# A change to a kernel

A Trainium2 kernel in raw Bass. Each change is traced through the code before it is run; then its result is given, and at the end why.

## The inputs

From the reference program:

~~~python
D_MODEL = 1024
BATCH = 1
SEQ = 256
DEPTH = 1
RET_HEADS = 4
RET_QK_DIM = 128
RET_V_DIM = 256
RET_CHUNK = 128
RET_QK_W = RET_HEADS * RET_QK_DIM
RET_V_W = RET_HEADS * RET_V_DIM
NA_HEADS = 8
NA_HEAD_DIM = 64
NA_W = NA_HEADS * NA_HEAD_DIM
GRID_W = 64
NA_WIN_ROWS = 8
NA_WIN_COLS = 16
NA_Q_BLOCK_COLS = 16
NA_K_BLOCK_COLS = 32
NA_REL_ROWS = 2 * NA_WIN_ROWS - 1
NA_REL_COLS = 2 * NA_WIN_COLS - 1
D_FF = 2816
RMS_EPS = 1e-6
ROPE_BASE = 10000.0
NEG_INF = -1e30
MIX_SPLITS = (RET_QK_W, RET_QK_W, RET_V_W, RET_V_W, NA_W, NA_W, NA_W, D_MODEL, D_MODEL)
MIX_IN_W = sum(MIX_SPLITS)
DEPTH_2 = 2
N_MIXERS = 2
N_MOBA_LAYERS = (DEPTH_2 + 1) // 2
N_DIFF_LAYERS = DEPTH_2 // 2
MOBA_HEAD_DIM = 64
MOBA_HEADS = D_MODEL // MOBA_HEAD_DIM
MOBA_BLOCK = 256
MOBA_TOPK = 3
MOBA_Q_CHUNK = 16
DIFF_HEAD_DIM = 64
DIFF_HEADS = D_MODEL // (2 * DIFF_HEAD_DIM)
DIFF_Q_BLOCK = 128
D_FF_2 = 4 * D_MODEL
ROPE_THETA = 500000.0
MOBA_ROT = MOBA_HEAD_DIM // 4
LN_EPS = 1e-5
def setup_inputs(seed=0):
    out = dict(first_inputs(seed))
    for name, value in second_inputs(seed + 1).items():
        if name != "x":
            out[name + "_2"] = value
    return out
def setup_inputs(seed=0):
    import zlib
    import numpy as np
    out = dict(_drawn_inputs(seed))
    spreads = {}
    factors = {'na_rel_bias': 8.0,
     'ffn2_post_norm': 3.357,
     'diff_lam_q1_2': 5.783,
     'diff_lam_k1_2': 4.168,
     'diff_lam_k2_2': 3.695,
     'diff_subln_g_2': 8.0}
    for name, (base, spread) in spreads.items():
        noise = np.random.default_rng([zlib.crc32(name.encode()), seed]).standard_normal(out[name].shape)
        drawn = base * np.exp(spread * noise) if base else spread * noise
        out[name] = __import__('jax').numpy.asarray(drawn.astype(out[name].dtype))
    for name, factor in factors.items():
        out[name] = (out[name] * factor).astype(out[name].dtype)
    return out
~~~

## The kernel

This version passes the check below. Parts that the changes do not touch are left out, as marked.

~~~python
from contextlib import ExitStack
import math
import numpy as np
import concourse.bass as bass
from concourse import mybir
ALU = mybir.AluOpType
ACT = mybir.ActivationFunctionType
AX = mybir.AxisListType
F32 = mybir.dt.float32
F32R = mybir.dt.float32r
U32 = mybir.dt.uint32
I32 = mybir.dt.int32
P = 128
# ... lines 14 to 17 left out
BANK = 512
# ... lines 19 to 27 left out
UNIT = 2048
RING = 6
AHEAD = 4
# ... lines 31 to 69 left out
BY_UNIT = (S_MIX, S_MOBA, S_DIFF)
ROOTED = (S_MOBA, S_MLP1, S_DIFF, S_MLP2)
PARTS_BEFORE = {S_FFN1: 0, S_MIX: 3, S_FFN2: 5, S_MOBA: 8, S_MLP1: 10, S_DIFF: 13, S_MLP2: 15}
OUT_BANK = {S_FFN1: 0, S_MIX: 4, S_FFN2: 0, S_MOBA: 4, S_MLP1: 0, S_DIFF: 4, S_MLP2: 0}
def quarter_bank(b, t, h):
# ... lines 75 to 80 stand in the diff
    return quarter(b, t, h) if b else 2 * h + t + 1
def by_pairs(b, t, h):
    return h == 0 and (1 <= b and t == 0 or b > S_MOBA)
def pair_no(b, t):
    return b if b <= S_MOBA else 2 * b + t - S_MOBA - 1
def quarter_buffer(b, t, h):
    return h if b else t
C_F1, C_MIX, C_F2, C_C, C_LNG, C_LNB = 0, 8, 16, 24, 32, 64
# ... lines 89 to 105 left out
def ring_slot(u):
    return u % RING
def landed(u):
    return 32 * (u // RING + 1)
class Steps:
    def __init__(self, sem):
        self.sem, self.n = sem, 0
    def inc(self, ins):
        ins.then_inc(self.sem, 1)
        self.n += 1
    def wait(self, eng):
        eng.wait_ge(self.sem, self.n)
def two_blocks_kernel(nc, d, out):
    with ExitStack() as ctx:
        def sb(name, shape, dt=F32):
            return ctx.enter_context(nc.sbuf_tensor(name, shape, dt))
        def sem(name):
            return ctx.enter_context(nc.semaphore(name))
# ... lines 124 to 126 left out
        w_raw = sb("w_raw", [P, RING, UNIT])
        lo_w = at("lo_w", [P, RING, UNIT], w_base)
        hi_w = sb("hi_w", [P, RING, UNIT], F32R)
        x = sb("x", [P, NT, D])
        xT_both = sb("xT", [P, KD, 2, SEQ], F32R)
        xT_hi, xT_lo = xT_both[:, :, 0, :], xT_both[:, :, 1, :]
# ... lines 133 to 147 left out
        vec_cols = sb("vec_cols", [P, 96])
# ... lines 149 to 175 left out
        ps = ctx.enter_context(nc.psum_tensor("ps", [P, 8 * BANK], F32))
        def bank(b, n=1):
            return ps[:, b * BANK:(b + n) * BANK]
        def part(off, n, t=None):
# ... lines 180 to 224 left out
        ada_mlp = part(4096, 2 * UNIT)
# ... lines 226 to 228 left out
        w_landed = [sem(f"w_landed{i}") for i in range(RING)]
        w_hi, w_lo, w_used = sem("w_hi"), sem("w_lo"), sem("w_used")
# ... lines 231 to 238 left out
        xT_done, xT_out, xT_lo_done = sem("xT_done"), sem("xT_out"), sem("xT_lo_done")
# ... lines 240 to 248 left out
        mod_landed = [sem("mod_landed0"), sem("mod_landed1")]
        mod_step = sem("mod_step")
        piece_done, mod_sums = sem("piece_done"), sem("mod_sums")
        vec_step, pool_step = sem("vec_step"), sem("pool_step")
# ... lines 253 to 259 stand in the diff
        exponent_done, decay_done = sem("exponent_done"), sem("decay_done")
        ret_s, ret_p, ret_y, ret_sq, ret_out = (sem("ret_" + n) for n in ("scores", "probs", "sums", "squares", "out"))
        gate_rg, gated, half_merged, merged = sem("gate_rg"), sem("gated"), sem("half_merged"), sem("merged")
        rel_zero, rel_in, rel_out, bias_in, bias_done = (
            sem(n) for n in ("rel_zero", "rel_in", "rel_out", "bias_in", "bias_done"))
# ... lines 265 to 281 left out
        def out_part(s, t, n):
            return bank(OUT_BANK[s] + 2 * t + n)
        def tile(t):
            return slice(t * P, (t + 1) * P)
        def half_cols(h):
            return slice(h * BANK, (h + 1) * BANK)
        @block.sync
        def _(sp):
# ... lines 290 to 292 left out
            def unit(u, src, k):
                slot_free(u)
                dst = w_raw[:, ring_slot(u), :].rearrange("p (k n) -> p k n", k=k)
                sp.dma_start(dst, src).then_inc(w_landed[ring_slot(u)], 32)
            def swiglu_in(u, w, i, half):
                slot_free(u)
                dst = w_raw[:, ring_slot(u), :].rearrange("p (k g f) -> p k g f", k=4, g=2)
                for g in range(2):
                    src = w[:, 4 * half:4 * half + 4, g, i * FF_B:(i + 1) * FF_B]
                    sp.dma_start(dst[:, :, g, :], src).then_inc(w_landed[ring_slot(u)], 16)
            def swiglu(u0, w_in, w_out):
                w_in = w_in.rearrange("(k p) (g f) -> p k g f", p=P, g=2)
                w_out = w_out.rearrange("(b k p) n -> p b k n", p=P, k=2)
                def out_unit(u, i):
                    slot_free(u)
                    dst = w_raw[:, ring_slot(u), :].rearrange("p (k n) -> p k n", k=2)
                    src = w_out[:, i:i + 1, :, :].rearrange("p b k n -> p (b k) n")
                    sp.dma_start(dst, src).then_inc(w_landed[ring_slot(u)], 32)
# ... lines 311 to 359 left out
            def first_half(w, half):
                dst = w_raw[:, 0, :].rearrange("p (k g f) -> p k g f", k=4, g=2)
                w = w.rearrange("(k p) (g f) -> p k g f", p=P, g=2)
                for g in range(2):
                    sp.dma_start(dst[:, 2 * half:2 * half + 2, g, :], w[:, 2 * half:2 * half + 2, g, 0:FF_B])\
                        .then_inc(w_landed[0] if half else first_landed, 16)
# ... lines 366 to 400 left out
        def _(pe):
            def low_ready(u):
                pe.wait_ge(w_lo, u + 1)
# ... lines 404 to 407 left out
            def in_unit(u, lhs, c0, banks, first, last, ch=None, part=False, tiles=range(NT)):
                low_ready(u)
                rhi = hi_w[:, ring_slot(u), :].rearrange("p (k n) -> p k n", k=4)
                rlo = lo_w[:, ring_slot(u), :].rearrange("p (k n) -> p k n", k=4)
                for t in tiles:
                    for k in range(4):
                        c = c0 + k
                        if t == 0 and ch is not None:
                            pe.wait_ge(ch_lo, ch + c + 1)
                        mm = three(bank(banks[t]), lhs[0][:, c, tile(t)], lhs[1][:, c, tile(t)], rhi[:, k, :],
                                   rlo[:, k, :], first and k == 0, last and k == 3)
# ... lines 419 to 422 left out
            def down_part(u, h, c0, t, n, first, last):
                rhi = hi_w[:, ring_slot(u), :].rearrange("p (k n) -> p k n", k=2)
                rlo = lo_w[:, ring_slot(u), :].rearrange("p (k n) -> p k n", k=2)
                for k in range(2):
                    mm = three(bank(2 * t + n), h[0][:, h[2] + c0 + k, tile(t)], h[1][:, h[2] + c0 + k, tile(t)],
                               rhi[:, k, half_cols(n)], rlo[:, k, half_cols(n)], first and k == 0, last and k == 1)
                return mm
            def down_unit(u, h, c0, first):
                low_ready(u)
                for t in range(NT):
                    for n in range(2):
                        mm = down_part(u, h, c0, t, n, first, False)
                mm.then_inc(w_used, 1)
            def down_tail(s, units, last_T, src, lo_done=hidT_lo):
                (u, h, c0, b), rest = units[0], units[1:]
                low_ready(u)
                pe.wait_ge(lo_done, b + 1)
                for n in range(2):
                    down_part(u, h, c0, 0, n, False, False)
# ... lines 442 to 446 left out
                for (u, h, c0, b), n in order:
                    low_ready(u)
                    pe.wait_ge(lo_done, b + 1)
                    mm = down_part(u, h, c0, 0, n, False, u == units[-1][0])
                    if u == units[-1][0]:
                        mm.then_inc(part_done, 1)
                for u, h, c0, b in units:
                    mm = down_part(u, h, c0, 1, 0, False, u == units[-1][0])
                mm.then_inc(part_done, 1)
                for i, (u, h, c0, b) in enumerate(units):
                    down_part(u, h, c0, 1, 1, False, u == units[-1][0]).then_inc(w_used, 1)
# ... lines 458 to 461 left out
            def x_quarter_T(b, t, h, src):
                if b == 0:
                    pe.wait_ge(ld_x[t], 16)
                elif b - 1 in RMS_STAGES:
                    pe.wait_ge(x_quarter, quarter(b - 1, t, h))
# ... lines 467 to 478 stand in the diff
                    pe.wait_ge(xT_lo_pair, pair_no(b, t))
                elif u == 0 and t == 0:
                    pe.wait_ge(first_x, 1)
                else:
                    pe.wait_ge(xT_lo_done, entry_quarter(b, t, half))
# ... lines 484 to 491 stand in the diff
                    if by_pairs(b, t, half) and k == 2:
                        pe.wait_ge(xT_lo_done, entry_quarter(b, t, half))
                    mm = three(bank(4 + 2 * block + t), xT_hi[:, 4 * half + k, tile(t)], xT_lo[:, 4 * half + k, tile(t)],
                               rhi[:, k, :], rlo[:, k, :], half == 0 and k == 0, half == 1 and k == 3)
# ... lines 496 to 523 left out
            def quadrant_sums(first, n, b):
                pe.wait_ge(piece_done, first + n)
                pe.matmul(ps[:, b * BANK:b * BANK + 16 * n], quad[:, :], piece_sums[:, 16 * first:16 * (first + n)],
# ... lines 527 to 532 left out
            xT = (xT_hi, xT_lo)
# ... lines 534 to 562 left out
            def mlp(s, u0, b0, t0):
                def up_turned(j):
# ... lines 565 to 569 left out
                    low_ready(u)
                    whi = hi_w[:, ring_slot(u), :].rearrange("p (k f) -> p k f", k=KD)
                    wlo = lo_w[:, ring_slot(u), :].rearrange("p (k f) -> p k f", k=KD)
                    for f in range(2):
                        dst, cols = bank(pair + f), slice(f * P, (f + 1) * P)
                        for k in range(KD):
                            both = xT_both[:, k, :, :].rearrange("p s n -> p (s n)")
                            if k > 0:
                                pe.matmul(dst[:, 0:SEQ], wlo[:, k, cols], xT_hi[:, k, :], start=False, stop=False)
                            mm = pe.matmul(dst, whi[:, k, cols], both, start=k == 0, stop=k == KD - 1)
                            if k == 0:
                                pe.matmul(dst[:, 0:SEQ], wlo[:, k, cols], xT_hi[:, k, :], start=False, stop=False)
# ... lines 582 to 609 left out
            def idle_products(n):
                for _ in range(n):
                    pe.matmul(ps[:, 3 * BANK:3 * BANK + SEQ], piece_acc[:, 0, 0:P], piece_acc[:, 0, SEQ:2 * SEQ],
                              start=True, stop=True)
            pe.wait_ge(still_zero, 1)
            idle_products(6)
            pe.wait_ge(ld_ident, 16)
            pe.wait_ge(ld_vec, VEC_LOADS)
            pe.transpose(ps[:, 2 * BANK:2 * BANK + 32], vec_rows[0:32, :], ident[0:32, 0:32]).then_inc(vecT, 1)
            x_quarter_T(0, 0, 0, x)
# ... lines 620 to 625 stand in the diff
            swiglu(S_FFN1, U_FFN1, B_FFN1, None)
            entry(U_MIX, S_MIX, x)
            def ret_scores(h):
                pe.wait_ge(headT_out, 3)
                if h >= 2:
# ... lines 631 to 649 left out
            def na_scores_of(pair):
# ... lines 651 to 654 left out
                for e in range(2):
                    row = slice(NA_D * e, NA_D * e + NA_D)
# ... lines 657 to 736 left out
            def attention(s, u0, pb, hb, ab, ch_o, diff):
# ... lines 738 to 744 left out
                def scores(c):
# ... lines 746 to 748 left out
                    for e in range(2):
                        row = slice(HD * e, HD * e + HD)
# ... lines 751 to 864 left out
        def _(act):
            def split_hi(u):
                if u >= N_UNITS:
                    return
                act.wait_ge(w_landed[ring_slot(u)], landed(u))
                act.activation(hi_w[:, ring_slot(u), :], w_raw[:, ring_slot(u), :], ACT.Copy).then_inc(w_hi, 1)
            def chunk_his(first, n, off, dst, dst0, scale=None):
                for k in range(n):
                    act.wait_ge(chunksT, first + (k | 1) + 1 - (CH_RET + KD if first >= CH_DIFF_O else CH_RET))
                    src = ps[:, off(k):off(k) + SEQ]
                    act.activation(dst[:, dst0 + k, :], src, ACT.Copy,
                                   scale=1.0 if scale is None else scale[:, k:k + 1]).then_inc(ch_act, 1)
            def quarter_out(b, t, h, scale, offset=None):
                n = entry_quarter(b, t, h)
                act.wait_ge(xT_done, n)
                if n > 2:
                    act.wait_ge(xT_lo_done, n - 2)
# ... lines 882 to 891 left out
                ins.then_inc(xT_out, 1)
# ... lines 893 to 895 left out
            def normalise(s, t):
                act.wait_ge(shift_done, 2 * (s - S_MOBA) + t + 1)
                for h in range(2):
                    z = zt[:, t, half_cols(h)]
                    act.activation(z, z, ACT.Identity, scale=rstd[:, t:t + 1], bias=shift[:, t:t + 1])\
# ... lines 901 to 908 left out
            def after_rms(s, next_unit, scale, offset=None):
# ... lines 910 to 912 left out
                split_hi(next_unit + 2)
                out_squares(s, 1, 0)
                quarter_out(b, 0, 0, scale, offset)
                quarter_out(b, 0, 1, scale, offset)
# ... lines 917 to 919 left out
                quarter_out(b, 1, 0, scale, offset)
                quarter_out(b, 1, 1, scale, offset)
                if offset is None:
                    x_squares(s, 1)
                split_hi(next_unit + 3)
            def after_ln(s, next_unit):
                b = s + 1
                scale, offset = aff_a[:, b - S_MOBA, :], aff_b[:, b - S_MOBA, :]
                root_of(s, 0)
                normalise(s, 0)
                quarter_out(b, 0, 0, scale, offset)
                quarter_out(b, 0, 1, scale, offset)
                root_of(s, 1)
                normalise(s, 1)
                quarter_out(b, 1, 0, scale, offset)
                quarter_out(b, 1, 1, scale, offset)
                split_hi(next_unit + 3)
            def small_vectors():
                act.wait_ge(small_in, 2)
                act.activation(dk[:, 1, :], dk[:, 0, :], ACT.Exp, scale=-1.0).then_inc(small_exp, 1)
                act.activation(lam[:, 2:4], lam[:, 0:2], ACT.Exp).then_inc(small_exp, 1)
            def swiglu(u0, b0, n, between=None):
                def activation(b, i):
                    act.wait_ge(w_used, u0 + 2 if i == 0 else u0 + 3 * i + 1 + (i == N_FF - 1) * -1)
                    if i >= 1:
                        act.wait_ge(hid_done, b)
                    for t in range(NT):
                        pair = 4 + 2 * (i % 2)
                        ins = act.activation(act_s[:, t, 0:FF_B], ps[:, (pair + t) * BANK:(pair + t) * BANK + FF_B],
                                             ACT.Silu, scale=rstd_x[:, t:t + 1])
                    ins.then_inc(act_done, 1)
                def hidden_hi(b, i):
                    act.wait_ge(hidT, b + 1)
                    off = (4 + 2 * (i % 2)) * BANK
                    hi, _, c0 = ffn_hT[i % 3]
                    act.activation(hi[:, c0:c0 + 2, :], ps[:, off:off + 2 * SEQ].rearrange("p (c n) -> p c n", c=2),
                                   ACT.Copy).then_inc(hidT_hi, 1)
                if u0 == U_FFN1:
                    act.wait_ge(rstd_x_done, n)
                    activation(b0, 0)
                    split_hi(u0 + LEAD + 1)
                else:
                    split_hi(u0 + LEAD + 1)
# ... lines 963 to 965 left out
                for i in range(N_FF - 2):
                    u, b = u0 + 2 + 3 * i, b0 + i
                    split_hi(u + LEAD)
                    hidden_hi(b, i)
                    split_hi(u + LEAD + 1)
                    activation(b + 1, i + 1)
                    split_hi(u + LEAD + 2)
# ... lines 973 to 975 left out
                split_hi(next_unit - 1)
# ... lines 977 to 979 left out
                split_hi(next_unit)
                split_hi(next_unit + 1)
            def mlp(u0, b0, t0):
                def activation(b, i):
                    act.wait_ge(w_used, u0 + 2 if i == 0 else u0 + 4 * i)
                    if i >= 1:
                        act.wait_ge(hid_done, b)
                    pair = 4 + 2 * (i % 2)
                    act.activation(act_s, bank(pair, 2).rearrange("p (t n) -> p t n", t=NT), ACT.Relu)\
                       .then_inc(act_done, 1)
                def hidden_hi(b, i):
                    act.wait_ge(hidT, b + 1)
                    pair = 4 + 2 * (i % 2)
                    hi, _, c0 = mlp_hT[i % 2]
                    act.activation(hi[:, c0:c0 + 4, :], bank(pair, 2).rearrange("p (c n) -> p c n", c=4),
                                   ACT.Copy).then_inc(hidT_hi, 1)
                def low_part(j):
# ... lines 997 to 999 left out
                    pair = bank(4 + 2 * (j % 2), 2).rearrange("p (f s n) -> p f s n", f=2, s=2)
                    act.activation(turned_lo, pair[:, :, 1, :], ACT.Copy).then_inc(up_low, 1)
                def turned_hi(j):
                    act.wait_ge(up_sq, t0 + j + 1)
                    hi, _, c0 = turned_hT[j % 4]
                    act.activation(hi[:, c0:c0 + 2, :], turned_sq, ACT.Copy).then_inc(turned_hi_done, 1)
                split_hi(u0 + 4)
                activation(b0, 0)
                split_hi(u0 + 5)
                hidden_hi(b0, 0)
                split_hi(u0 + 6)
                activation(b0 + 1, 1)
                for u in range(7, 10):
                    split_hi(u0 + u)
                hidden_hi(b0 + 1, 1)
                for j in range(N_TURN - 1):
                    low_part(j)
                    split_hi(u0 + 10 + 2 * j)
                    turned_hi(j)
                    if j < N_TURN - 2:
                        split_hi(u0 + 11 + 2 * j)
                low_part(N_TURN - 1)
                split_hi(u0 + 31)
                turned_hi(N_TURN - 1)
                split_hi(u0 + 32)
                if u0 == U_MLP1:
                    split_hi(u0 + 33)
                    split_hi(u0 + 34)
            def vector(dst, src):
                act.dma_start(dst, src).then_inc(ld_vec, 16)
            for col, name in ((C_F1, "ffn1_pre_norm"), (C_MIX, "mix_pre_norm"), (C_F2, "ffn2_pre_norm"), (C_C, "c_2")):
                vector(vec_rows[col:col + KD, :], d[name].rearrange("o (k p) -> (o k) p", p=P))
# ... lines 1032 to 1050 stand in the diff
            def mix_out(b):
                name, j = MIX_BLOCKS[b]
                act.wait_ge(w_used, U_MIX + 2 * b + 2)
                if b == 0:
                    act.wait_ge(rstd_x_done, 2)
# ... lines 1056 to 1063 left out
                func = {"rg": ACT.Silu, "gr": ACT.Sigmoid, "gn": ACT.Sigmoid}.get(name, ACT.Copy)
                col = slice(j * BANK, (j + 1) * BANK)
                for t in range(NT):
# ... lines 1067 to 1069 left out
                    ins = act.activation(dst, bank(4 + 2 * (b % 2) + t), func, scale=rstd_x[:, t:t + 1])
                ins.then_inc(proj_out, 1)
            u = U_MIX
            for slot in range(2 * N_MIX):
                if slot % 2 == 0 and slot >= 2:
                    mix_out(slot // 2 - 1)
                if 0 <= slot - 17 < NA_H:
# ... lines 1077 to 1080 left out
                    act.activation(na_probsT[h % 2], bank(2), ACT.Copy).then_inc(at_p, 1)
# ... lines 1082 to 1096 left out
                if 0 <= slot - 15 < NA_H:
# ... lines 1098 to 1101 left out
                    for t in range(NT):
                        ins = act.activation(na_probs[h % 2][:, t * SEQ:(t + 1) * SEQ], na_scores[:, t * SEQ:(t + 1) * SEQ],
                                             ACT.Exp, scale=-1.0, bias=top[:, 0, 0, t:t + 1],
                                             accum_out=total[:, h % 2, t:t + 1])
                    ins.then_inc(at_e, 1)
                if 0 <= slot - 19 < NA_H and slot % 2 == 1:
                    pair = (slot - 19) // 2
                    act.wait_ge(at_o, 2 * pair + 2)
                    act.activation(hT_hi[:, pair, :], ps[:, 3 * BANK:3 * BANK + SEQ], ACT.Copy).then_inc(ch_act, 1)
                split_hi(u + slot + AHEAD)
            mix_out(N_MIX - 1)
            chunk_his(CH_RET, KD, lambda k: k * SEQ, xT_hi, 0)
            for slot in range(2 * N_MIX, 2 * N_MIX + 5):
                split_hi(u + slot + AHEAD)
            chunk_his(CH_MERGED, 4, lambda k: 6 * BANK + k * SEQ, hT_hi, 0)
            for slot in range(2 * N_MIX + 5, 2 * N_MIX + 7):
                split_hi(u + slot + AHEAD)
            chunk_his(CH_MERGED + 4, 4, lambda k: k * SEQ, xT_hi, 4)
            split_hi(U_FFN2 + 1)
            after_rms(S_MIX, U_FFN2, vec_cols[:, C_F2:C_F2 + KD])
            swiglu(U_FFN2, B_FFN2, 3)
            after_rms(S_FFN2, U_MOBA, aff_a[:, 0, :], aff_b[:, 0, :])
            def attention(u0, pb, hb, ab, ch_o, diff):
                def project_out(b):
# ... lines 1126 to 1130 left out
                    for t in range(NT):
                        dst = v2[:, t, j * BANK:(j + 1) * BANK] if name == "v" else stage2[n % 2][:, t, :]
                        ins = act.activation(dst, bank(4 + 2 * (b % 2) + t), ACT.Copy)
                    ins.then_inc(proj_out, 1)
                def weights_out(c):
# ... lines 1136 to 1139 left out
                    act.activation(dst[:, 0:n], ps[:, 2 * BANK:2 * BANK + n], ACT.Copy).then_inc(at_p, 1)
                def exps(c):
# ... lines 1142 to 1146 left out
                    for e in range(2):
                        for t, cols in enumerate([slice(0, P), slice(P, 3 * P)]):
                            pr = probs[c % 2][:, e * 3 * P:(e + 1) * 3 * P][:, cols]
                            ins = act.activation(pr, pr, ACT.Exp, scale=-1.0, bias=top[:, c % 2, e, t:t + 1],
# ... lines 1151 to 1161 left out
                def modulation_rows(n):
                    act.wait_ge(mod_T, n + 1)
                    rows, off = (32, 3 * BANK + SEQ) if n else (64, 3 * BANK)
                    act.activation(mod_rows[0:rows, :], ps[0:rows, off:off + P], ACT.Copy).then_inc(mod_row, 1)
                def norm_root_of(n):
                    act.wait_ge(norm_in, n + 1)
                    act.activation(head_root[:, n, :], head_sq[:, 2 * n:2 * n + 2, :].rearrange("p c t -> p (c t)"),
                                   ACT.Sqrt, scale=1.0 / P).then_inc(norm_root, 1)
                def pair_his(n):
                    base = PAIR_BANK[n] * BANK
                    chunk_his(ch_o + 2 * n, 2, lambda k: base + k * SEQ, xT_hi, 2 * n)
                def output_hi(c):
                    act.wait_ge(at_o, ab + c + 1)
                    act.activation((hT_hi if c < 4 else xT_hi)[:, c, :], ps[:, 3 * BANK + SEQ:4 * BANK], ACT.Copy)\
                       .then_inc(ch_act, 1)
                def last_heads_out():
                    act.wait_ge(headT, hb + 4)
                    act.wait_ge(headT_out, hb + 3)
                    act.activation(k2T[1], bank(0, 2).rearrange("p (c n) -> p c n", c=4), ACT.Copy).then_inc(headT_out, 1)
# ... lines 1181 to 1256 left out
            act.activation(z, z, ACT.Identity, scale=rstd[:, 0:1], bias=shift[:, 0:1]).then_inc(side_normed, 1)
            root_of(S_MLP2, 1)
        @block.vector
        def _(vec):
            steps = Steps(vec_step)
            def then(ins):
                steps.inc(ins)
                steps.wait(vec)
            def split_lo(u):
                if u >= N_UNITS:
                    return
                vec.wait_ge(w_hi, u + 1)
                vec.tensor_tensor(lo_w[:, ring_slot(u), :], w_raw[:, ring_slot(u), :], hi_w[:, ring_slot(u), :].bitcast(F32),
                                  ALU.subtract).then_inc(w_lo, 1)
            def split_lo_half(u, h):
                cols = slice(h * UNIT // 2, (h + 1) * UNIT // 2)
                vec.wait_ge(w_hi, u + 1)
                ins = vec.tensor_tensor(lo_w[:, ring_slot(u), cols], w_raw[:, ring_slot(u), cols],
# ... lines 1275 to 1277 left out
                else:
                    steps.wait(vec)
                    ins.then_inc(w_lo, 1)
            def chunk_los(first, n, off, hi, lo, dst0, scale=None):
                for k in range(n):
                    vec.wait_ge(ch_act, first + (k | 1) + 1)
                    src = ps[:, off(k):off(k) + SEQ]
                    h = hi[:, dst0 + k, :].bitcast(F32)
                    if scale is None:
                        ins = vec.tensor_tensor(lo[:, dst0 + k, :], src, h, ALU.subtract)
                    else:
                        ins = vec.scalar_tensor_tensor(out=lo[:, dst0 + k, :], in0=src, scalar=scale[:, k:k + 1],
                                                       in1=h, op0=ALU.mult, op1=ALU.subtract)
                    ins.then_inc(ch_lo, 1)
            def quarter_split(b, t, h):
                src = quarter_f32[quarter_buffer(b, t, h)].rearrange("p (c n) -> p c n", c=4)
                hi, lo = xT_hi[:, 4 * h:4 * h + 4, tile(t)], xT_lo[:, 4 * h:4 * h + 4, tile(t)]
                if by_pairs(b, t, h):
# ... lines 1296 to 1299 left out
                    hi, lo, src = hi[:, 2:4, :], lo[:, 2:4, :], src[:, 2:4, :]
                vec.wait_ge(xT_out, entry_quarter(b, t, h))
                then(vec.tensor_copy(hi, src))
                vec.tensor_tensor(lo, src, hi.bitcast(F32), ALU.subtract).then_inc(xT_lo_done, 1)
# ... lines 1304 to 1327 left out
            def x_factor(n):
                vec.wait_ge(xsq_done, NT * n)
                rsqrt(rstd_x[:, :], sq_x[:, :], NT, 1.0 / D, RMS_EPS)
                vec.engine_nop().then_inc(rstd_x_done, 1)
# ... lines 1332 to 1337 left out
            def rms_finish(s, t):
                first, v = newton[:, 0, 3:4], newton[:, 1, 3:4]
# ... lines 1340 to 1369 left out
            def ln_moments(t, h):
                z = zt[:, t, half_cols(h)]
                steps.wait(vec)
# ... lines 1373 to 1375 left out
            def ln_variance(s, t):
                steps.wait(vec)
# ... lines 1378 to 1389 left out
            def ln_finish(t):
                v = newton[:, 0, 3:4]
                steps.wait(vec)
# ... lines 1393 to 1422 left out
            def finish():
# ... lines 1424 to 1427 left out
                def shifted(t, h):
                    steps.wait(vec)
# ... lines 1430 to 1442 left out
            def hidden_lo(b, i, chunks, h):
                hi, lo, c0 = h
                vec.wait_ge(hidT_hi, b + 1)
                src = ps[:, (4 + 2 * (i % 2)) * BANK:(4 + 2 * (i % 2)) * BANK + chunks * SEQ]
                vec.tensor_tensor(lo[:, c0:c0 + chunks, :], src.rearrange("p (c n) -> p c n", c=chunks),
                                  hi[:, c0:c0 + chunks, :].bitcast(F32), ALU.subtract).then_inc(hidT_lo, 1)
            def piece_half(p, half, buf):
                vec.wait_ge(mod_landed[half], 16 * p + 16)
                acc = piece_acc[:, 0, :]
                for k in range(4):
# ... lines 1453 to 1458 left out
                    else:
                        vec.wait_ge(mod_step, KD * p + c)
                        ins = vec.scalar_tensor_tensor(out=acc, in0=row, scalar=c_act[:, c:c + 1], in1=acc,
# ... lines 1462 to 1468 left out
            def mod_columns(n, b, c0, cols):
                vec.wait_ge(mod_sums, n)
                for g in range(4):
                    rows = slice(32 * g, 32 * g + 32)
                    src = ps[rows, b * BANK:b * BANK + 4 * cols].rearrange("p (c g) -> p c g", g=4)[:, :, g]
                    ins = vec.tensor_tensor(mod_cols[rows, c0:c0 + cols], src, adab_cols[rows, c0:c0 + cols], ALU.add)
                then(ins)
            def swiglu(u0, b0, first, p0, n_pieces, between=None, sums=None):
                def product(b, i):
# ... lines 1478 to 1480 left out
                    for t in range(NT):
                        off = (4 + 2 * (i % 2) + t) * BANK + FF_B
                        ins = vec.scalar_tensor_tensor(out=hid[:, t, 0:FF_B], in0=ps[:, off:off + FF_B],
# ... lines 1484 to 1492 left out
                for i in range(N_FF - 2):
                    u, b = u0 + 2 + 3 * i, b0 + i
                    piece = p0 + i - first if 0 <= i - first < n_pieces else None
# ... lines 1496 to 1523 left out
            def mlp(u0, b0, t0, s_before, p0=None):
# ... lines 1525 to 1529 left out
                def turned_square(j):
                    pair = bank(4 + 2 * (j % 2), 2).rearrange("p (f s n) -> p f s n", f=2, s=2)
# ... lines 1532 to 1536 left out
                def turned_low(j):
                    hi, lo, c0 = turned_hT[j % 4]
                    vec.wait_ge(turned_hi_done, t0 + j + 1)
                    vec.tensor_tensor(lo[:, c0:c0 + 2, :], turned_sq, hi[:, c0:c0 + 2, :].bitcast(F32), ALU.subtract)\
# ... lines 1541 to 1588 left out
            def mod_affine(j):
                layer, g = (0, 3) if j == 1 else (1, 3 * (j - 2))
                mods = mod_cols[:, :].rearrange("p (l g k) -> p l g k", l=2, g=6)
                ln_g = vec_cols[:, C_LNG:C_LNG + 4 * KD].rearrange("p (j k) -> p j k", k=KD)
                ln_b = vec_cols[:, C_LNB:C_LNB + 4 * KD].rearrange("p (j k) -> p j k", k=KD)
# ... lines 1594 to 1596 left out
            def later_vectors():
                vec.wait_ge(vecT, 2)
                vec.tensor_copy(vec_cols[:, C_LNG:C_LNG + 64], ps[:, 2 * BANK:2 * BANK + 64])
                vec.tensor_copy(adab_cols[:, :], ps[:, 2 * BANK + P:2 * BANK + P + 96]).then_inc(vec_out, 1)
            def small_vectors():
# ... lines 1602 to 1622 left out
                then(vec.tensor_tensor(lam[:, 0:1], lam[:, 3:4], lam[:, 2:3], ALU.subtract))
                then(vec.tensor_scalar(lam[:, 0:1], lam[:, 0:1], -LAMBDA_INIT, None, ALU.add))
                then(vec.tensor_scalar(subln[:, :], subln[:, :], 1.0 - LAMBDA_INIT, None, ALU.mult))
            vec.memset(piece_acc[:, 0, :], 0.0).then_inc(still_zero, 1)
            vec.memset(table_in[:, :], 0.0).then_inc(table_zero, 1)
# ... lines 1628 to 1663 stand in the diff
            vec.wait_ge(ld_tab, 16 * 3)
            for slot in range(2 * N_MIX):
                if 0 <= slot - 15 < NA_H:
                    h = slot - 15
                    vec.wait_ge(at_s, h + 1)
# ... lines 1669 to 1673 left out
                    then(vec.scalar_tensor_tensor(out=na_scores, in0=bank(h % 2), scalar=-NA_D ** -0.5,
                                                  in1=bias[h % 2].rearrange("p t n -> p (t n)"),
                                                  op0=ALU.mult, op1=ALU.subtract))
# ... lines 1677 to 1688 left out
                if slot in (2, 4):
# ... lines 1690 to 1693 left out
                    for t in range(NT):
# ... lines 1695 to 1702 left out
                        vec.tensor_tensor(a, tm[0], tm[1], ALU.subtract)
                        ins = vec.tensor_tensor(b, tm[2], tm[3], ALU.add)
# ... lines 1705 to 1707 left out
                if slot in (4, 6, 8, 10):
                    n = slot // 2 - 2
                    vec.wait_ge(headT, n + 1)
                    vec.tensor_copy([qT, kT, nqT, nkT][n], bank(2 * (n % 2), 2).rearrange("p (c n) -> p c n", c=4))\
                       .then_inc(headT_out, 1)
                if 0 <= slot - 9 < RET_H:
# ... lines 1714 to 1718 left out
                    vec.scalar_tensor_tensor(out=ret_probs[h % 2], in0=bank(h % 2), scalar=RET_DK ** -0.5,
# ... lines 1720 to 1736 left out
                if slot in (16, 18):
# ... lines 1738 to 1740 left out
                    col = slice(j * BANK, (j + 1) * BANK)
                    vec.tensor_tensor(y_nat[:, :, col], y_nat[:, :, col], silu_rg[j], ALU.mult).then_inc(gated, 1)
                if 0 <= slot - 19 < NA_H and slot % 2 == 1:
                    pair = (slot - 19) // 2
                    vec.wait_ge(ch_act, CH_NA + pair + 1)
                    vec.tensor_tensor(hT_lo[:, pair, :], ps[:, 3 * BANK:3 * BANK + SEQ], hT_hi[:, pair, :].bitcast(F32),
                                      ALU.subtract).then_inc(ch_lo, 1)
                split_lo(U_MIX + slot + AHEAD)
            def both(first):
                return bank(first, 2).rearrange("p (t n) -> p t n", t=NT)
            u = U_MIX + 2 * N_MIX
            cols = [slice(0, BANK), slice(BANK, 2 * BANK)]
            chunk_los(CH_RET, KD, lambda k: k * SEQ, xT_hi, xT_lo, 0)
            split_lo(u + AHEAD)
            for n in range(2):
                vec.wait_ge(w_used, u + n + 1)
                vec.wait_ge(proj_out, PB_MIX + N_MIX)
                vec.tensor_tensor(g_na[:, :, cols[n]], g_na[:, :, cols[n]], both(6 - 2 * n), ALU.mult)\
                   .then_inc(half_merged, 1)
                split_lo(u + n + 1 + AHEAD)
            split_lo(u + 3 + AHEAD)
            def merge(n):
                vec.wait_ge(w_used, u + 4 + 2 * n)
                vec.wait_ge(half_merged, n + 1)
                then(vec.tensor_tensor(g_ret[:, :, cols[n]], g_ret[:, :, cols[n]], both(2 * n), ALU.mult))
                vec.tensor_tensor(g_ret[:, :, cols[n]], g_ret[:, :, cols[n]], g_na[:, :, cols[n]], ALU.add)\
                   .then_inc(merged, 1)
            merge(0)
            split_lo(u + 4 + AHEAD)
            chunk_los(CH_MERGED, 4, lambda k: 6 * BANK + k * SEQ, hT_hi, hT_lo, 0)
            split_lo(u + 5 + AHEAD)
            merge(1)
            split_lo(u + 6 + AHEAD)
            chunk_los(CH_MERGED + 4, 4, lambda k: k * SEQ, xT_hi, xT_lo, 4)
            split_lo(u + 7 + AHEAD)
# ... lines 1776 to 1778 left out
            def attention(u0, pb, hb, ab, ch_o, diff):
                def rotate(n):
# ... lines 1781 to 1793 left out
                    vec.tensor_tensor(a, tm[0], tm[1], ALU.subtract)
                    vec.tensor_tensor(b, tm[2], tm[3], ALU.add).then_inc(rot_done, 1)
                def heads_out(n):
                    vec.wait_ge(headT, hb + n + 1)
                    dst = [q2T[0], k2T[0], q2T[1], k2T[1]][n]
                    vec.tensor_copy(dst, bank(0, 2).rearrange("p (c n) -> p c n", c=4)).then_inc(headT_out, 1)
# ... lines 1800 to 1814 left out
                def combine(c):
                    vec.wait_ge(at_e, ab + c + 1)
                    vec.wait_ge(at_t, ab + c)
                    first, second = total[:, c % 4, 0:NT], total[:, c % 4, NT:2 * NT]
# ... lines 1819 to 1823 left out
                    for t, cols in enumerate([slice(0, P), slice(P, 3 * P)]):
                        ins = vec.scalar_tensor_tensor(out=probs_w[:, cols], in0=probs[c % 2][:, 3 * P:6 * P][:, cols],
# ... lines 1826 to 1828 left out
                def shares(c):
# ... lines 1830 to 1834 left out
                    for t, cols in enumerate([slice(0, P), slice(P, 3 * P)]):
                        n = (t + 1) * P
                        ins = vec.tensor_tensor(both[:, :, cols], both[:, :, cols],
# ... lines 1838 to 1869 left out
                def outputs(c):
# ... lines 1871 to 1877 left out
                    else:
                        vec.wait_ge(ch_act, ch_o + c + 1)
                        hi, lo = (hT_hi, hT_lo) if c < 4 else (xT_hi, xT_lo)
# ... lines 1881 to 1974 left out
        def _(pool):
# ... lines 1976 to 1992 left out
            pool.wait_ge(w_lo, AHEAD)
# ... lines 1994 to 2003 left out
            pool.wait_ge(w_lo, RING + 1)
# ... lines 2005 to 2038 left out
            pool.wait_ge(xT_lo_done, quarter(S_FFN2, 1, 1))
# ... lines 2040 to 2102 left out
~~~

## The check

Each version is built for the chip and then run in the instruction-level simulator with its race detector on. The run must end, and the outputs must be finite and agree with the reference within bounds. A version can fail by a data race, a semaphore race, a deadlock, NaN or inf, wrong values, a read of memory that it has not written, or a refusal by the build. The simulator fills memory that was never written with NaN and refuses most reads of bytes that still belong to an earlier tile. The race detector takes semaphore waits and drains, with what follows from them, as order. Queue order serves between TensorE's matmuls and transposes, except in the row-tile case below; on another engine it does not order a compute instruction's write after an earlier compute instruction's read, whatever the distance. It also counts as data races, when nothing orders them, two engines on one PSUM bank and 32-partition quadrant, reads included; two matmuls from different row tiles of one tiling mode into one bank and quadrant; and two Pool instructions in which different Q7 cores both read or both write the same 16 partitions, the cores being counted from each operand's start partition. A wait on an engine's compute instruction covers its earlier compute instructions. Most reads of SBUF or PSUM bytes last written under another tensor's name are refused, padding included.

## Change 1, to the kernel above

~~~diff
--- before.py
+++ after.py
@@ -75,6 +75,8 @@
     if b >= 1 and b - 1 in BY_UNIT:
         return 2 * t + h
     return (6, 7, 0, 1)[2 * t + h]
+def first_chunk(c):
+    return (quarter_bank(0, 0, 0), 5)[c // 2] * BANK + c % 2 * P
 def quarter(b, t, h):
     return 4 * b + 2 * t + h + 1
 def entry_quarter(b, t, h):
@@ -253,7 +255,7 @@
         ld_ident, ld_x = sem("ld_ident"), [sem("ld_x0"), sem("ld_x1")]
         table_zero, still_zero = sem("table_zero"), sem("still_zero")
         first_landed, first_hi, first_lo = sem("first_landed"), sem("first_hi"), sem("first_lo")
-        first_x = sem("first_x")
+        first_x, first_x_hi = sem("first_x"), sem("first_x_hi")
         ld_vec, ld_vec2, ld_const, ld_row, ld_tab = sem("ld_vec"), sem("ld_vec2"), sem("ld_const"), sem("ld_row"), sem("ld_tab")
         vecT, vec_out, c_done = sem("vecT"), sem("vec_out"), sem("c_done")
         small_exp, small_in = sem("small_exp"), sem("small_in")
@@ -467,12 +469,12 @@
                 else:
                     pe.wait_ge(z_quarter, quarter(b - 1 - S_MOBA, t, h))
                 for c in range(4):
-                    off = quarter_bank(b, t, h) * BANK + c * P
+                    off = first_chunk(c) if (b, t, h) == (0, 0, 0) else quarter_bank(b, t, h) * BANK + c * P
                     mm = pe.transpose(ps[:, off:off + P], src[:, t, (4 * h + c) * P:(4 * h + c + 1) * P], ident[:, :])
                 mm.then_inc(xT_done, 1)
             def entry_unit(u, b, t, block, half, between=None):
-                if u == 0:
-                    pe.wait_ge(first_lo, 1)
+                if u <= 1:
+                    pe.wait_ge(first_lo, u + 1)
                 else:
                     low_ready(u)
                 if by_pairs(b, t, half):
@@ -484,8 +486,8 @@
                 rhi = hi_w[:, ring_slot(u), :].rearrange("p (k n) -> p k n", k=4)
                 rlo = lo_w[:, ring_slot(u), :].rearrange("p (k n) -> p k n", k=4)
                 for k in range(4):
-                    if u == 0 and k == 2:
-                        pe.wait_ge(w_lo, 1)
+                    if u <= 1 and k == 2:
+                        low_ready(u)
                         pe.wait_ge(xT_lo_done, entry_quarter(b, t, half))
                     if k == 2 and between is not None:
                         between()
@@ -620,6 +622,7 @@
             x_quarter_T(0, 1, 0, x)
             x_quarter_T(0, 0, 1, x)
             x_quarter_T(0, 1, 1, x)
+            idle_products(4)
             for u, block, half in [(U_FFN1, 0, 0), (U_FFN1 + 1, 0, 1), (U_FFN1 + 2, 1, 0)]:
                 for t in range(NT):
                     entry_unit(u, 0, t, block, half)
@@ -1032,19 +1035,26 @@
             act.wait_ge(table_zero, 2)
             act.activation(table_in[:, 1:2], table_in[:, 0:1], ACT.Copy)
             f1 = vec_cols[:, C_F1:C_F1 + KD]
+            act.wait_ge(vec_out, 1)
+            act.wait_ge(xT_done, 1)
+            for c in (2, 3):
+                src = ps[:, first_chunk(c):first_chunk(c) + P]
+                act.activation(xT_hi[:, c, tile(0)], src, ACT.Copy, scale=f1[:, c:c + 1]).then_inc(first_x_hi, 1)
             act.wait_ge(first_landed, 32)
             act.activation(hi_w[:, 0, 0:UNIT // 2], w_raw[:, 0, 0:UNIT // 2], ACT.Copy).then_inc(first_hi, 1)
             act.wait_ge(w_landed[0], 32)
             act.activation(hi_w[:, 0, UNIT // 2:UNIT], w_raw[:, 0, UNIT // 2:UNIT], ACT.Copy).then_inc(w_hi, 1)
-            act.wait_ge(vec_out, 1)
             quarter_out(0, 1, 0, f1)
             quarter_out(0, 0, 1, f1)
-            split_hi(1)
+            act.wait_ge(w_landed[ring_slot(1)], landed(1))
+            act.activation(hi_w[:, 1, 0:UNIT // 2], w_raw[:, 1, 0:UNIT // 2], ACT.Copy).then_inc(first_hi, 1)
+            act.activation(hi_w[:, 1, UNIT // 2:UNIT], w_raw[:, 1, UNIT // 2:UNIT], ACT.Copy).then_inc(w_hi, 1)
             quarter_out(0, 1, 1, f1)
-            for u in range(2, AHEAD):
-                split_hi(u)
+            split_hi(2)
             for t in range(NT):
                 x_squares(-1, t)
+            for u in range(3, AHEAD):
+                split_hi(u)
             act.activation(c_act[:, :], vec_cols[:, C_C:C_C + KD], ACT.Silu).then_inc(c_done, 1)
             swiglu(U_FFN1, B_FFN1, 1, small_vectors)
             after_rms(S_FFN1, U_MIX, vec_cols[:, C_MIX:C_MIX + KD])
@@ -1628,36 +1638,41 @@
             vec.memset(ln_eps[:, :], LN_EPS).then_inc(table_zero, 1)
             vec.wait_ge(vecT, 1)
             vec.tensor_copy(vec_cols[:, 0:32], ps[:, 2 * BANK:2 * BANK + 32]).then_inc(vec_out, 1)
-            def first_quarter(c0):
-                vec.wait_ge(xT_done, 1)
-                if c0 == 0:
-                    vec.wait_ge(vec_out, 1)
-                hi, lo = xT_hi[:, :, tile(0)], xT_lo[:, :, tile(0)]
-                src = bank(quarter_bank(0, 0, 0)).rearrange("p (c n) -> p c n", c=4)
-                for c in (c0, c0 + 1):
-                    steps.inc(vec.tensor_scalar(hi[:, c, :], src[:, c, :], vec_cols[:, C_F1 + c:C_F1 + c + 1], None, ALU.mult))
-                steps.wait(vec)
-                for c in (c0, c0 + 1):
-                    ins = vec.scalar_tensor_tensor(out=lo[:, c, :], in0=src[:, c, :], scalar=vec_cols[:, C_F1 + c:C_F1 + c + 1],
-                                                   in1=hi[:, c, :].bitcast(F32), op0=ALU.mult, op1=ALU.subtract)
-                    if c == 2:
-                        ins.then_inc(xT_out, 1)
-                ins.then_inc(xT_lo_done if c0 else first_x, 1)
-            first_quarter(0)
+            hi, lo = xT_hi[:, :, tile(0)], xT_lo[:, :, tile(0)]
+            first = [ps[:, first_chunk(c):first_chunk(c) + P] for c in range(4)]
+            def first_low_part(c):
+                return vec.scalar_tensor_tensor(out=lo[:, c, :], in0=first[c], scalar=vec_cols[:, C_F1 + c:C_F1 + c + 1],
+                                                in1=hi[:, c, :].bitcast(F32), op0=ALU.mult, op1=ALU.subtract)
+            def low_half(u, h):
+                cols = slice(h * UNIT // 2, (h + 1) * UNIT // 2)
+                return vec.tensor_tensor(lo_w[:, u, cols], w_raw[:, u, cols], hi_w[:, u, cols].bitcast(F32), ALU.subtract)
+            vec.wait_ge(xT_done, 1)
+            vec.wait_ge(vec_out, 1)
+            for c in range(2):
+                steps.inc(vec.tensor_scalar(hi[:, c, :], first[c], vec_cols[:, C_F1 + c:C_F1 + c + 1], None, ALU.mult))
+            steps.wait(vec)
+            steps.inc(first_low_part(0))
+            steps.wait(vec)
+            first_low_part(1).then_inc(first_x, 1)
+            vec.wait_ge(first_x_hi, 2)
+            first_low_part(2).then_inc(xT_out, 1)
+            vec.wait_ge(xT_out, 1)
+            first_low_part(3).then_inc(xT_lo_done, 1)
             vec.wait_ge(first_hi, 1)
-            vec.tensor_tensor(lo_w[:, 0, 0:UNIT // 2], w_raw[:, 0, 0:UNIT // 2], hi_w[:, 0, 0:UNIT // 2].bitcast(F32),
-                              ALU.subtract).then_inc(first_lo, 1)
-            first_quarter(2)
+            low_half(0, 0).then_inc(first_lo, 1)
             vec.wait_ge(w_hi, 1)
-            vec.tensor_tensor(lo_w[:, 0, UNIT // 2:UNIT], w_raw[:, 0, UNIT // 2:UNIT],
-                              hi_w[:, 0, UNIT // 2:UNIT].bitcast(F32), ALU.subtract).then_inc(w_lo, 1)
+            low_half(0, 1).then_inc(w_lo, 1)
             quarter_split(0, 1, 0)
             quarter_split(0, 0, 1)
-            split_lo(1)
+            vec.wait_ge(first_hi, 2)
+            low_half(1, 0).then_inc(first_lo, 1)
+            vec.wait_ge(w_hi, 2)
+            low_half(1, 1).then_inc(w_lo, 1)
             quarter_split(0, 1, 1)
-            for u in range(2, AHEAD):
+            split_lo(2)
+            x_factor(1)
+            for u in range(3, AHEAD):
                 split_lo(u)
-            x_factor(1)
             vec.wait_ge(c_done, 1)
             swiglu(U_FFN1, B_FFN1, 1, 0, PIECES[0], small_vectors)
             after_rms(S_FFN1, U_MIX, row_ffn, 0.5)
~~~

### Trace

1. Hunks in order.
   - `first_chunk(c)`: chunks 0,1 go to `quarter_bank(0, 0, 0)` at columns 0 and 128; chunks 2,3 go to bank 5 at columns 0 and 128.
   - New semaphore `first_x_hi`.
   - `x_quarter_T` uses `first_chunk` for (0,0,0). `entry_unit` waits `first_lo >= u + 1` for u = 0 and 1, and `low_ready(u)` at k = 2.
   - `idle_products(4)` is added after the four x transposes (bank 3, `piece_acc`).
   - ACT: two scaled copies of chunks 2,3 into `xT_hi`; unit 1 split in halves; `split_hi(3)` moved after `x_squares`.
   - DVE: the first quarter is rewritten with waits on `first_x_hi` and `xT_out`; unit 1 lows in halves; `x_factor(1)` moved before `split_lo(3)`.

2. Bank numbers. For b = 0, `return (6, 7, 0, 1)[2 * t + h]` gives (0,0,0) bank 6, (t0,h1) bank 7, (t1,h0) bank 0, (t1,h1) bank 1. So chunks 0,1 are at 6*512 + 0 and 128, and chunks 2,3 at 5*512 + 0 and 128. Each 128-column fp32 output stays inside its bank.

3. Does the product in bank 5 collide with reads of chunks 2,3? `three(bank(4 + 2 * block + t), ...)` for unit 0 writes bank 4 with t = 0 and bank 5 with t = 1. The t = 0 trip at k = 2 waits `xT_lo_done >= entry_quarter(0,0,0)` = 2*0+0+1 = 1. That increment is on `first_low_part(3)`, which follows `first_low_part(2)` and the wait `first_x_hi >= 2`. Both ACT reads and both DVE reads of bank 5 therefore precede the t = 1 trip. While ACT reads bank 5, DVE reads bank 6, and PE transposes into 0, 7, 1 and writes idle products to 3. The bank rule in the Trainium skill's PSUM page (no two engines in one bank and quadrant) is kept.

4. Bank 6 for unit 2, block 1, t = 0: its DVE reads of chunks 0,1 lie before `first_x` and `xT_lo_done` 1, both waited by PE earlier. Bank 7's reader `quarter_out(0,0,1)` feeds `quarter_split(0,0,1)`, whose `xT_lo_done` 3 is waited in unit 1. No overlap.

5. Can the added `idle_products(4)` read `piece_acc` while DVE later overwrites it? The zeros come from the memset signalled by `still_zero`, already waited. ACT's first `activation(b0, 0)` waits `w_used >= u0 + 2`, raised by PE after these products, and `piece` starts at i = 1 in the vector `swiglu`. Part of that loop is left out, but the chain through `act_done` reaches it. Bank 3 is otherwise touched by later PE work only. Nothing found.

6. Unit 1 halves. ACT raises `first_hi` to 2 after half 0 and `w_hi` to 2 after half 1. DVE waits `first_hi` 2 before `low_half(1, 0)` and `w_hi` 2 before `low_half(1, 1)`. `first_lo` goes 1 then 2, `w_lo` 1 then 2. PE waits `first_lo` 2 before k = 0 of unit 1 and `low_ready(1)`, that is `w_lo` 2, at k = 2. k = 0,1 cover columns 0:1024, the first half. Counts match; only ACT raises `first_hi` and `w_hi`, only DVE raises the lows.

7. Reordering of `x_squares` and `x_factor(1)`. ACT issues `split_hi(2)`, then both squares, then `split_hi(3)`. DVE does `split_lo(2)` (`w_hi` 3), `x_factor(1)` (`xsq_done` 2), `split_lo(3)` (`w_hi` 4). ACT needs nothing in between from DVE's `x_factor`, so there is no cycle.

8. Operands of the two ACT copies: PSUM source, a [P,1] scale from `vec_cols`, F32R SBUF output. `vec_out` 1 and `xT_done` 1 are waited first. Chunk highs 0,1 are written by DVE and waited through `steps.wait(vec)` before being read as `in1`. Legal and ordered.

9. `xT_out`. DVE does `first_low_part(2).then_inc(xT_out, 1)` and then `vec.wait_ge(xT_out, 1)`. Which increments can meet that wait? The other incrementer is ACT: `quarter_out` ends in `ins.then_inc(xT_out, 1)`. ACT's stream is: `vec_out` 1, `xT_done` 1, two copies, `first_landed`, first half, `w_landed[0]`, second half, `quarter_out(0, 1, 0)`. There n = 2: `act.wait_ge(xT_done, 2)`, and `if n > 2` is false, so no `xT_lo_done` wait. `xT_done` 2 comes from PE's (0,1,0) transposes, which wait `ld_x[1]` only.

10. Does anything place ACT's increment after DVE's first? The last thing ACT takes from DVE is `vec_out`, raised well before `first_low_part(2)`. DVE meanwhile may still be held on its lows. So either DVE's or ACT's increment may bring `xT_out` to 1, and nothing orders ACT's increment against the wait for 1. Lines 882 to 891 are left out; the printed waits of `quarter_out` hold nothing back for n = 2.

11. Was this already so before? The old code raised `xT_out` from DVE at c == 2 too, but its smallest wait was `quarter_split(0, 1, 0)` at 2. The third increment, from `quarter_out(0, 0, 1)`, has n = 3 and waits `xT_lo_done >= 1`, which follows DVE's increment. So 2 could only mean those two. The new wait for 1 is the first one that two different increments can satisfy. Values would survive it, since `first_low_part(3)` does not read what `first_low_part(2)` writes.

12. Weighing: banks, halves, reorderings and operands close. The one fault is `vec.wait_ge(xT_out, 1)`, ambiguous between DVE's own increment and ACT's `quarter_out(0, 1, 0)` one. It rests on missing order rather than timing, so a detector working on order should report it on any schedule. The forecast is a semaphore race on `xT_out`.

Verdict before the run: it fails with a semaphore race (chance of passing: 10 in 100).

### Result

The version failed with a semaphore race.

~~~text
SemaphoreRace: DVE (I-8276) waits for semaphore $125 xT_out >= 1, which can be met by DVE (I-8274) (incremented it to 1) and also by Activation (I-6934) (incremented it to 2): on hardware the wait may pass after either.
~~~

## Trying a fix

Steps 9 to 11 found this fault. DVE (I-8274) is `first_low_part(2)`; Activation (I-6934) is the increment ending `quarter_out(0, 1, 0, f1)`; DVE (I-8276) is the wait for 1. Chunk 3 needs nothing from chunk 2, so a repair drops that wait and keeps both increments.

~~~diff
--- before.py
+++ after.py
@@ -1657,5 +1657,4 @@
             vec.wait_ge(first_x_hi, 2)
             first_low_part(2).then_inc(xT_out, 1)
-            vec.wait_ge(xT_out, 1)
             first_low_part(3).then_inc(xT_lo_done, 1)
             vec.wait_ge(first_hi, 1)
~~~

The smallest wait on `xT_out` is then 2 again, met only by DVE's and ACT's first increments; the third follows `xT_lo_done` 1, whose instruction comes after `first_low_part(2)` on DVE. `first_low_part(3)` reads highs already covered by `first_x_hi` 2 and writes its own columns. The remaining risk is a second fault behind the first one, in the reordered squares or the left-out parts of `quarter_out`; the printed counts show none. Chance of passing: 88 in 100.

The patched version passed the check.

The pass confirms that `vec.wait_ge(xT_out, 1)` was the only fault the check saw; the patched version was not run on a chip. Deleting the line cures the race: no printed DVE wait on `xT_out` below 2 remains, and both increments stay. It gives up only the spacing between the last two low parts. The bank, idle-product and unit 1 hunks passed together, so none is proven alone.

## Why change 1 failed

The rule: an increment that a wait does not count, but that could bring the semaphore to the waited value in place of one it counts, is safe only if ordered after the wait or after the increments it counted. Before the change DVE's smallest `xT_out` wait was for 2, counting both free increments, with the third behind `xT_lo_done` 1.

On a chip the wait could pass early, but `first_low_part(3)` reads nothing that `first_low_part(2)` writes, so by the code no value would change; only the checker objects. Not run on a chip.

The trace in hindsight. The forecast was right, and by the true cause. Steps 9 and 10 decided it, and step 11 rightly showed why the earlier wait at 2 was sound. Step 5 wrongly said that bank 3 is otherwise touched by later PE work only: ACT and DVE read it later too, as in `act.activation(hT_hi[:, pair, :], ps[:, 3 * BANK:3 * BANK + SEQ], ACT.Copy)`, and the fault did not turn on it. Step 5 also leaned on left-out lines of the vector `swiglu`, and step 10 on left-out lines inside `quarter_out`; the message settles step 10's doubt. The pass of the patched version, which keeps the bank 5 chunks, the halved unit 1 and the idle products, fits the closings of steps 3, 5 and 6 in the simulator. The trace named no second fault, and the run showed none.

To carry over. When a change adds or lowers a wait on a semaphore that more than one engine or queue increments, list every increment that could bring it to the waited value, and check that each increment the wait does not count is ordered after the wait or after those it does count.
